# A change to a kernel

A Trainium2 kernel in Tile. Each change is traced through the code before it is run; then its result is given, and at the end why.

## The inputs

From the reference program:

~~~python
D_MODEL = 2048
BATCH = 1
SEQ = 512
DEPTH = 1
N_MIXERS = 4
Q_BLOCK = 128
EPS = 1e-6
FOX_HEADS = 16
FOX_HEAD_DIM = D_MODEL // FOX_HEADS
LRU_WIDTH = 2688
LRU_BLOCKS = 16
LRU_BLOCK_DIM = LRU_WIDTH // LRU_BLOCKS
CONV_WIDTH = 4
LRU_C = 8.0
SB_HEADS = 16
SB_HEAD_DIM = D_MODEL // SB_HEADS
MLSTM_HEADS = 4
MLSTM_QK_DIM = D_MODEL // 2 // MLSTM_HEADS
MLSTM_V_DIM = D_MODEL // MLSTM_HEADS
MLSTM_CHUNK = 64
MLSTM_M_INIT = -1e30
D_FF = 4 * D_MODEL
kernel_name = 'interleaved_fox_rglru_stickbreak_mlstm_trunk'
_drawn_inputs = setup_inputs
def setup_inputs(seed: int = 0) -> dict:
    key = jax.random.key(seed)
    ks = jax.random.split(key, 24)
    n0, n1, n2, n3 = _n_of(0), _n_of(1), _n_of(2), _n_of(3)
    D, W, NB, bd = D_MODEL, LRU_WIDTH, LRU_BLOCKS, LRU_BLOCK_DIM
    x = jax.random.normal(ks[0], (BATCH, SEQ, D), jnp.float32)
    norm_g = 1.0 + 0.02 * jax.random.normal(ks[1], (DEPTH, 4, D), jnp.float32)
    mlp_w1 = _dense(ks[2], (DEPTH, D, D_FF), D)
    mlp_w2 = _dense(ks[3], (DEPTH, D_FF, D), D_FF)
    fox_w_in = _dense(ks[4], (n0, D, 3 * D + FOX_HEADS), D)
    fox_b_f = 3.0 + 0.1 * jax.random.normal(ks[5], (n0, FOX_HEADS), jnp.float32)
    fox_w_out = _dense(ks[6], (n0, D, D), D)
    lru_w_in = _dense(ks[7], (n1, D, 2 * W), D)
    lru_conv_w = _dense(ks[8], (n1, CONV_WIDTH, W), CONV_WIDTH)
    lru_conv_b = 0.01 * jax.random.normal(ks[9], (n1, W), jnp.float32)
    lru_w_r = _dense(ks[10], (n1, NB, bd, bd), bd)
    lru_b_r = 0.01 * jax.random.normal(ks[11], (n1, W), jnp.float32)
    lru_w_i = _dense(ks[12], (n1, NB, bd, bd), bd)
    lru_b_i = 0.01 * jax.random.normal(ks[13], (n1, W), jnp.float32)
    a_c = jax.random.uniform(ks[14], (n1, W), jnp.float32, minval=0.9, maxval=0.999)
    p = a_c ** (1.0 / LRU_C)
    lru_lambda = jnp.log(p) - jnp.log1p(-p)
    lru_w_out = _dense(ks[15], (n1, W, D), W)
    sb_w_in = _dense(ks[16], (n2, D, 3 * D), D)
    sb_w_out = _dense(ks[17], (n2, D, D), D)
    mlstm_w_in = _dense(ks[18], (n3, D, 3 * D + 2 * MLSTM_HEADS), D)
    mlstm_b_if = jnp.stack([-1.0 + 0.1 * jax.random.normal(ks[19], (n3, MLSTM_HEADS), jnp.float32),
                            3.0 + 0.1 * jax.random.normal(ks[20], (n3, MLSTM_HEADS), jnp.float32)], axis=1)
    mlstm_head_g = 1.0 + 0.02 * jax.random.normal(ks[21], (n3, D), jnp.float32)
    mlstm_w_out = _dense(ks[22], (n3, D, D), D)
    return {'x': x, 'norm_g': norm_g, 'mlp_w1': mlp_w1, 'mlp_w2': mlp_w2,
            'fox_w_in': fox_w_in, 'fox_b_f': fox_b_f, 'fox_w_out': fox_w_out,
            'lru_w_in': lru_w_in, 'lru_conv_w': lru_conv_w, 'lru_conv_b': lru_conv_b,
            'lru_w_r': lru_w_r, 'lru_b_r': lru_b_r, 'lru_w_i': lru_w_i, 'lru_b_i': lru_b_i,
            'lru_lambda': lru_lambda, 'lru_w_out': lru_w_out,
            'sb_w_in': sb_w_in, 'sb_w_out': sb_w_out,
            'mlstm_w_in': mlstm_w_in, 'mlstm_b_if': mlstm_b_if, 'mlstm_head_g': mlstm_head_g,
            'mlstm_w_out': mlstm_w_out}
def setup_inputs(seed=0):
    import zlib
    import numpy as np
    out = dict(_drawn_inputs(seed))
    spreads = {}
    factors = {}
    for name, (base, spread) in spreads.items():
        noise = np.random.default_rng([zlib.crc32(name.encode()), seed]).standard_normal(out[name].shape)
        drawn = base * np.exp(spread * noise) if base else spread * noise
        out[name] = __import__('jax').numpy.asarray(drawn.astype(out[name].dtype))
    for name, factor in factors.items():
        out[name] = (out[name] * factor).astype(out[name].dtype)
    return out
~~~

## The kernel

This version passes the check below. Parts that the changes do not touch are left out, as marked.

~~~python
import math
from contextlib import ExitStack
import concourse.bass as bass
import concourse.tile as tile
from concourse import mybir
from concourse.masks import make_identity
from concourse._compat import with_exitstack
F32 = mybir.dt.float32
F32R = mybir.dt.float32r
AF = mybir.ActivationFunctionType
ALU = mybir.AluOpType
AX = mybir.AxisListType
P = 128
S = 512
D = 2048
H = 16
DFF = 8192
KT = D // P
FT = DFF // P
# ... lines 20 to 46 stand in the diff
            if between:
                between(i)
            nc.sync.dma_start(raw[:, c], src[:, c])
            nc.scalar.copy(hi[:, c], raw[:, c])
            nc.vector.tensor_tensor(out=lo[:, c], in0=raw[:, c], in1=f32(hi[:, c]), op=ALU.subtract)
        return hi, lo
    def mm3(o, a, b, start, stop):
        nc.tensor.matmul(o, a[0], b[0], start=start, stop=False)
        nc.tensor.matmul(o, a[0], b[1], start=False, stop=False)
# ... lines 56 to 63 stand in the diff
        nc.vector.tensor_scalar(out=s, in0=s, scalar1=0.25 / D, scalar2=0.25 * EPS, op0=ALU.mult, op1=ALU.add)
        return s
    def rsqrt_mean(r, last, part, pool, n, name):
        v = pool.tile([P, n], F32, tag=f"rs_v{n}", name=f"v_{name}", bufs=2)
        y = pool.tile([P, n], F32, tag=f"rs_y{n}", name=f"y_{name}", bufs=2)
        nc.vector.scalar_tensor_tensor(out=v, in0=last, scalar=0.25 / D, in1=part, op0=ALU.mult, op1=ALU.add)
        if n == 1:
            nc.scalar.activation(y, last, AF.Sqrt, bias=part, scale=0.25 / D)
        else:
            nc.scalar.activation(y, v, AF.Sqrt)
        nc.vector.reciprocal(r, y)
        nc.vector.tensor_tensor(out=v, in0=v, in1=r, op=ALU.mult)
        nc.vector.tensor_tensor(out=v, in0=v, in1=y, op=ALU.add)
        nc.vector.reciprocal(r, v)
    def to_row(col, pool, name):
        ps = psum_att(f"row_{name}")
        for t in range(TT):
            dg = pool.tile([P, P], F32, tag="dg", name=f"dg_{name}_{t}", bufs=2)
            nc.vector.tensor_scalar(out=dg, in0=ident, scalar1=col[:, t:t + 1], scalar2=None, op0=ALU.mult)
            nc.tensor.matmul(ps[:, t * P:(t + 1) * P], ones, dg, start=True, stop=True)
        return ps
    ones = cpool.tile([P, P], F32, name="ones")
    nc.vector.memset(ones, 1.0)
    gc = cpool.tile([P, 2, KT], F32, name="gc")
    nc.scalar.dma_start(gc, gcol)
    bft = cpool.tile([H, 1], F32, name="bft")
# ... lines 90 to 97 stand in the diff
        nc.scalar.activation(t, ones[:, 0:1], AF.Sqrt)
    load_sqrt()
    warm = psum_att("warm")
    for i in range(WARM):
        nc.tensor.matmul(warm[:, 0:P], ones, ones, start=True, stop=True)
# ... lines 103 to 109 stand in the diff
        rq = vp.tile([P, S], F32, name="rq")
        cum = vp.tile([H, S], F32, name="cum")
        xg = []
        def v_units(g, before=None):
            pv = [psum_acc(f"pv_{g}_{t}") for t in range(TT)]
            def unit(kb):
                def go():
                    if before:
                        w = load_split(wv[g, kb], f"v{g}_{kb}", 2, lambda i: before(2 * kb + i))
                    else:
                        w = load_split(wv[g, kb], f"v{g}_{kb}")
                    for kk in range(2):
                        k = 2 * kb + kk
                        b = [z[:, kk * 512:(kk + 1) * 512] for z in w]
                        for t in range(TT):
                            a = [z[:, t * P:(t + 1) * P] for z in xg[k]]
                            mm3(pv[t], a, b, k == 0, k == KT - 1)
                return go
# ... lines 128 to 135 stand in the diff
                    vs.append((vh, vl))
                v32 = vp.tile([P, 512], F32, tag="v32", name=f"v32_{g}")
                nc.scalar.activation(v32, pv[TT - 1], AF.Copy, scale=r0col[:, TT - 1:TT])
                return vs, v32
            return [unit(kb) for kb in range(8)], evac
        with ExitStack() as st:
            sp = st.enter_context(tc.tile_pool(name="sp", bufs=2))
# ... lines 143 to 145 left out
            def prep_x(k):
                xr = sp.tile([P, S], F32, tag="xr", name=f"xr_{k}", bufs=4)
                nc.sync.dma_start(xr, xT[:, k, :])
                ah, al = act_pair()
# ... lines 150 to 160 left out
                else:
                    sq = sp.tile([P, S], F32, tag="sq", name=f"sq_{k}")
# ... lines 163 to 193 left out
            nc.vector.tensor_scalar(out=u, in0=e, scalar1=1.0, scalar2=None, op0=ALU.add)
            lnu = small("lnu")
            nc.scalar.activation(lnu, u, AF.Ln)
            nc.vector.scalar_tensor_tensor(out=e, in0=u, scalar=-1.0, in1=e, op0=ALU.add, op1=ALU.subtract)
            nc.vector.tensor_tensor(out=lnu, in0=lnu, in1=e, op=ALU.subtract)
            nc.vector.scalar_tensor_tensor(out=z, in0=z, scalar=0.0, in1=lnu, op0=ALU.min, op1=ALU.subtract)
# ... lines 200 to 206 stand in the diff
                def go():
                    src = wq if which == "q" else wk
                    if hb == 0:
                        res["p" + which] = psum_acc(f"p{which}_{h}")
                    ps = res["p" + which]
                    w = load_split(src[h, :, hb * 1024:(hb + 1) * 1024], f"{which}{h}_{hb}")
                    for kk in range(8):
                        k = hb * 8 + kk
                        a = [zz[:, kk * P:(kk + 1) * P] for zz in w]
# ... lines 216 to 223 stand in the diff
                        res[which] = (th, tl)
                        res[which + "32"] = t
                return go
            return [unit("q", 0), unit("q", 1), unit("k", 0), unit("k", 1)], res
        def attention(h, res, vs, v32):
            hl = h % 4
            lg, pts = [], []
            def scores():
# ... lines 232 to 235 left out
                for i in range(TT):
                    n = (i + 1) * P
                    ps = psum_att(f"s_{h}_{i}")
# ... lines 239 to 253 left out
            def turn():
                for j in range(TT):
                    n = S - j * P
                    ps = psum_att(f"t_{h}_{j}")
                    for i in range(j, TT):
                        nc.tensor.transpose(ps[:, (i - j) * P:(i - j + 1) * P], lg[i][:, j * P:(j + 1) * P], ident)
                    if j == TT - 1:
                        t = ap_.tile([P, P], F32, tag="pt3", name=f"pt3_{h}")
# ... lines 262 to 269 stand in the diff
            def values():
                ps = psum_att(f"o_{h}")
                c = slice(hl * P, (hl + 1) * P)
# ... lines 273 to 281 stand in the diff
            units, res = proj(h)
            if h % 4 == 0 and h > 0:
                vu, evac_v = v_units(h // 4)
                for n, u in enumerate(vu):
# ... lines 286 to 294 left out
            for n, u in enumerate(units):
# ... lines 296 to 300 left out
                elif pending and n == 3:
                    pending[2]()
                elif h == 0 and n == 2:
                    pcc = psum_att("pcc")
                    for t in range(TT):
                        nc.tensor.transpose(pcc[:, t * H:(t + 1) * H], cum[:, t * P:(t + 1) * P], ident[:H, :H])
                    nc.vector.tensor_copy(ccol, pcc[:, 0:TT * H].rearrange("p (t h) -> p t h", t=TT))
# ... lines 308 to 316 stand in the diff
            w = load_split(wo[c, kb], f"o{c}_{kb}")
            for kk in range(2):
                h = 2 * kb + kk
                if o_hl[h] is None:
                    split_o(h)
                b = [zz[:, kk * 512:(kk + 1) * 512] for zz in w]
                for t in ts:
                    mm3(py[t], [zz[:, t * P:(t + 1) * P] for zz in o_hl[h]], b, h == 0, h == H - 1)
        for kb in range(8):
            out_unit(py0, 0, kb)
            if kb == 0:
                pending[0]()
            elif kb == 2:
                pending[1]()
# ... lines 331 to 550 stand in the diff
    from concourse.bass_utils import run_bass_kernel_spmd
    a = {n: np.asarray(v) for n, v in inputs.items()}
    x = a["x"][0]
    w_in = a["fox_w_in"][0]
    def by_column(w):
        n = w.shape[1] // P
# ... lines 557 to 563 stand in the diff
        "wq": by_column(w_in[:, :D]),
        "wk": by_column(w_in[:, D:2 * D]),
# ... lines 566 to 573 stand in the diff
    }
    arrays = {n: np.ascontiguousarray(v) for n, v in arrays.items()}
    nc = bacc.Bacc("TRN2", target_bir_lowering=False, num_devices=1)
    aps = {n: nc.dram_tensor(f"in_{n}", v.shape, mybir.dt.from_np(v.dtype), kind="ExternalInput").ap() for n, v in arrays.items()}
    out = nc.dram_tensor("out_y", (S, D), F32, kind="ExternalOutput").ap()
    with tile.TileContext(nc) as tc:
        fox_layer(tc, *aps.values(), out)
    r = run_bass_kernel_spmd(nc, [{f"in_{n}": v for n, v in arrays.items()}], core_ids=[0])
    return r.results[0]["out_y"].reshape(1, S, D)
~~~

## The check

Each version is built for the chip and then run in the instruction-level simulator with its race detector on. The run must end, and the outputs must be finite and agree with the reference within bounds. A version can fail by a data race, a semaphore race, a deadlock, NaN or inf, wrong values, a read of memory that it has not written, or a refusal by the build. The simulator fills memory that was never written with NaN and refuses most reads of bytes that still belong to an earlier tile. Tile gives a tile its slot at its first write; tiles of one tag take their slots in the order in which the code first writes them, while other ready work may be reordered; a deadlock over slots is found when the kernel is built. The race detector takes semaphore waits and drains, with what follows from them, as order. Queue order serves between TensorE's matmuls and transposes, except in the row-tile case below; on another engine it does not order a compute instruction's write after an earlier compute instruction's read, whatever the distance. It also counts as data races, when nothing orders them, two engines on one PSUM bank and 32-partition quadrant, reads included; two matmuls from different row tiles of one tiling mode into one bank and quadrant; and two Pool instructions in which different Q7 cores both read or both write the same 16 partitions, the cores being counted from each operand's start partition. A wait on an engine's compute instruction covers its earlier compute instructions. Most reads of SBUF or PSUM bytes last written under another tensor's name are refused, padding included.

## Change 1, to the kernel above

~~~diff
--- before.py
+++ after.py
@@ -20,27 +20,44 @@
 TT = S // P
 NC = D // 512
 NPLACE = KT + 2
+SLOT = 7 * 256
+NRING = 8
+WBASE = NRING * 2 * SLOT
+NCOL = WBASE + 4 * SLOT
+ABASE = NPLACE * 1024
+NPAIR = FT // 2
+NSTR = NPAIR - 2
+CHUNK = 6
 WARM = 9
 EPS = 1e-6
 NEG = -3.0e38
 @with_exitstack
-def fox_layer(ctx, tc, xT, x, wq, wk, wv, wf, wo, w1, w2, gcol, grow, bf, out):
+def fox_layer(ctx, tc, xT, x, wq, wk, wv, wf, wo, w1p, w1s, w2s, w2p, gcol, grow, bf, out):
     nc = tc.nc
-    wpool = ctx.enter_context(tc.tile_pool(name="wpool", bufs=4))
     cpool = ctx.enter_context(tc.tile_pool(name="cpool", bufs=1))
+    wpool = ctx.enter_context(tc.tile_pool(name="wpool", bufs=3))
     ps_acc = ctx.enter_context(tc.tile_pool(name="ps_acc", bufs=4, space=bass.MemoryType.PSUM))
     ps_att = ctx.enter_context(tc.tile_pool(name="ps_att", bufs=4, space=bass.MemoryType.PSUM))
     dpool = ctx.enter_context(tc.tile_pool(name="dpool", bufs=1, space=bass.MemoryType.DRAM))
+    opr = cpool.tile([P, NCOL], F32R, name="opr")
     def psum_acc(name):
         return ps_acc.tile([P, 512], F32, tag="acc", name=name)
     def psum_att(name):
         return ps_att.tile([P, 512], F32, tag="att", name=name)
+    bank = [0]
+    def psum(name):
+        bank[0] += 1
+        return psum_acc(name) if bank[0] % 8 in (1, 2, 3, 4) else psum_att(name)
     def f32(ap):
         return ap.bitcast(F32)
+    def raw_tile(name):
+        return wpool.tile([P, 2048], F32, tag="raw", name=name)
+    wplace = [-1]
     def load_split(src, name, pieces=1, between=None):
-        raw = wpool.tile([P, 1024], F32, tag="raw", name=f"raw_{name}", bufs=3)
-        hi = wpool.tile([P, 1024], F32R, tag="whi", name=f"whi_{name}")
-        lo = wpool.tile([P, 1024], F32R, tag="wlo", name=f"wlo_{name}")
+        wplace[0] += 1
+        at = WBASE + wplace[0] % 3 * 2048
+        raw = raw_tile(f"raw_{name}")
+        hi, lo = opr[:, at:at + 1024], opr[:, at + 1024:at + 2048]
         n = 1024 // pieces
         for i in range(pieces):
             c = slice(i * n, (i + 1) * n)
@@ -56,8 +73,10 @@
         nc.tensor.matmul(o, a[1], b[0], start=False, stop=stop)
     def act_pair():
         place[0] += 1
-        i = place[0] % NPLACE
-        return acth[:, i, :], actl[:, i, :]
+        i = place[0] % NPLACE * 1024
+        return opr[:, i:i + 512], opr[:, i + 512:i + 1024]
+    def att_op(at, n):
+        return opr[:, ABASE + at:ABASE + at + n], opr[:, ABASE + at + n:ABASE + at + 2 * n]
     def part_mean(ssq, n, pool, name):
         s = pool.tile([P, n], F32, tag=f"pm_{n}", name=f"s_{name}", bufs=2)
         nc.vector.tensor_reduce(s, ssq, axis=AX.X, op=ALU.add)
@@ -90,8 +109,6 @@
     nc.gpsimd.dma_start(bft, bf)
     ident = cpool.tile([P, P], F32, name="ident")
     make_identity(nc, ident)
-    acth = cpool.tile([P, NPLACE, 512], F32R, name="acth")
-    actl = cpool.tile([P, NPLACE, 512], F32R, name="actl")
     place = [-1]
     def load_sqrt():
         t = cpool.tile([P, 1], F32, tag="sqt", name="sqt")
@@ -103,7 +120,7 @@
     r0col = cpool.tile([P, TT], F32, name="r0col")
     ccol = cpool.tile([P, TT, H], F32, name="ccol")
     cumd = dpool.tile([H, S], F32, name="cumd")
-    vpool = ctx.enter_context(tc.tile_pool(name="vpool", bufs=1))
+    od = dpool.tile([H, P, S], F32, name="od")
     with ExitStack() as att:
         vp = att.enter_context(tc.tile_pool(name="vp", bufs=1))
         rrow = vp.tile([P, S], F32, name="rrow")
@@ -128,8 +145,7 @@
             def evac():
                 vs = []
                 for t in range(TT):
-                    vh = vp.tile([P, 512], F32R, tag=f"vh{t}", name=f"vh_{g}_{t}")
-                    vl = vp.tile([P, 512], F32R, tag=f"vl{t}", name=f"vl_{g}_{t}")
+                    vh, vl = att_op(1024 * t, 512)
                     r = r0col[:, t:t + 1]
                     nc.scalar.activation(vh, pv[t], AF.Copy, scale=r)
                     nc.vector.scalar_tensor_tensor(out=vl, in0=pv[t], scalar=r, in1=f32(vh), op0=ALU.mult, op1=ALU.subtract)
@@ -200,7 +216,6 @@
             nc.vector.tensor_tensor_scan(out=cum, data0=ones[:H, 0:1].to_broadcast([H, S]), data1=z, initial=0.0, op0=ALU.mult, op1=ALU.add)
             nc.gpsimd.dma_start(cumd, cum)
         ap_ = att.enter_context(tc.tile_pool(name="ap_", bufs=1))
-        att32 = [None] * H
         def proj(h):
             res = {}
             def unit(which, hb):
@@ -216,8 +231,7 @@
                         mm3(ps, a, xg[k], k == 0, k == KT - 1)
                     if hb == 1:
                         t = ap_.tile([P, S], F32, tag=which + "32", name=f"{which}32_{h}")
-                        th = ap_.tile([P, S], F32R, tag=which + "h", name=f"{which}h_{h}")
-                        tl = ap_.tile([P, S], F32R, tag=which + "l", name=f"{which}l_{h}")
+                        th, tl = att_op(4096 if which == "q" else 5120, S)
                         nc.vector.tensor_tensor(out=t, in0=ps, in1=rq if which == "q" else rrow, op=ALU.mult)
                         nc.scalar.copy(th, t)
                         nc.vector.tensor_tensor(out=tl, in0=t, in1=f32(th), op=ALU.subtract)
@@ -262,8 +276,7 @@
                         nc.scalar.copy(t, ps[:, :n])
                         pts.append(t)
                     else:
-                        th = ap_.tile([P, n], F32R, tag=f"pth{j}", name=f"pth_{h}_{j}")
-                        tl = ap_.tile([P, n], F32R, tag=f"ptl{j}", name=f"ptl_{h}_{j}")
+                        th, tl = att_op(6144 + (0, 1024, 1792)[j], n)
                         nc.scalar.copy(th, ps[:, :n])
                         nc.vector.tensor_tensor(out=tl, in0=ps[:, :n], in1=f32(th), op=ALU.subtract)
                         pts.append((th, tl))
@@ -273,9 +286,9 @@
                 for j in range(TT - 1):
                     mm3(ps[:, j * P:], [vv[:, c] for vv in vs[j]], pts[j], j == 0, False)
                 nc.tensor.matmul(ps[:, (TT - 1) * P:], v32[:, c], pts[TT - 1], start=False, stop=True)
-                o = vpool.tile([P, S], F32, tag="yg", name=f"o32_{h}", bufs=H)
+                o = ap_.tile([P, S], F32, tag="o32", name=f"o32_{h}", bufs=4)
                 nc.scalar.copy(o, ps)
-                att32[h] = o
+                nc.sync.dma_start(od[h], o)
             return scores, turn, values
         pending = None
         for h in range(H):
@@ -308,9 +321,11 @@
             pending = attention(h, res, *vcur)
         o_hl = [None] * H
         def split_o(h):
+            o = ap_.tile([P, S], F32, tag="o32", name=f"o_{h}", bufs=4)
+            nc.sync.dma_start(o, od[h])
             ah, al = act_pair()
-            nc.scalar.copy(ah, att32[h])
-            nc.vector.tensor_tensor(out=al, in0=att32[h], in1=f32(ah), op=ALU.subtract)
+            nc.scalar.copy(ah, o)
+            nc.vector.tensor_tensor(out=al, in0=o, in1=f32(ah), op=ALU.subtract)
             o_hl[h] = (ah, al)
         py0 = [psum_acc(f"py_0_{t}") for t in range(TT)]
         def out_unit(py, c, kb, ts=range(TT)):
@@ -331,220 +346,346 @@
             elif kb == 4:
                 pending[2]()
                 load_sqrt()
-    mp = ctx.enter_context(tc.tile_pool(name="mp", bufs=1, reuse_waits="tile"))
-    g1b = mp.tile([P, D], F32, tag="gb", name="g1b")
-    nc.gpsimd.dma_start(g1b, grow[0, :].partition_broadcast(P))
+    AOF = [1, 6, 0, 4, 3, 5, 2]
+    def t8_combine(z):
+        nc.vector.tensor_tensor(out=z[:, 4:6], in0=z[:, 1:3], in1=z[:, 0:1].to_broadcast([P, 2, 256]), op=ALU.add)
+        nc.vector.scalar_tensor_tensor(out=z[:, 6], in0=z[:, 4], scalar=-1.0, in1=z[:, 2], op0=ALU.mult, op1=ALU.subtract)
+        nc.vector.tensor_tensor(out=z[:, 7], in0=z[:, 3], in1=z[:, 6], op=ALU.subtract)
+    def split7(z, at):
+        hi, lo = slots(at, 7), slots(at + SLOT, 7)
+        nc.scalar.copy(hi, z[:, 1:8])
+        nc.vector.tensor_tensor(out=lo, in0=z[:, 1:8], in1=f32(hi), op=ALU.subtract)
+        return hi, lo
+    def slots(at, n):
+        return opr[:, at:at + n * 256].rearrange("p (n c) -> p n c", c=256)
+    tplace = [0]
+    def load_seven(src, name):
+        raw = raw_tile(f"raw_{name}").rearrange("p (n c) -> p n c", c=256)
+        nc.sync.dma_start(raw[:, 0:4], src)
+        t8_combine(raw)
+        tplace[0] += 1
+        return split7(raw, WBASE + tplace[0] % 2 * 2 * SLOT)
+    def mm3b(o, a, b, start, stop):
+        nc.tensor.matmul(o, a[0], b[0], start=start, stop=False, skip_group_check=True)
+        nc.tensor.matmul(o, a[0], b[1], start=False, stop=False, skip_group_check=True)
+        nc.tensor.matmul(o, a[1], b[0], start=False, stop=stop, skip_group_check=True)
+    RA = 8 * 10 * 256
+    def xop(p, i):
+        if i < 2:
+            at, step = RA + p * 1024 + i * 256, 512
+        else:
+            at, step = p * 2560 + (i - 2) * 256, 1280
+        return opr[:, at:at + 256], opr[:, at + step:at + step + 256]
     ssq = cpool.tile([P, TT, NC], F32, name="ssq")
-    yg, xt = {}, {}
-    def evac_y(py, c, ts):
-        cs = slice(c * 512, (c + 1) * 512)
-        for t in ts:
-            junk = mp.tile([P, 512], F32, tag="junk", name=f"jy_{c}_{t}", bufs=2)
-            nc.scalar.activation(junk, py[t], AF.Square, accum_out=ssq[:, t, c:c + 1])
-            y = vpool.tile([P, 512], F32, tag="yg", name=f"yg_{c}_{t}", bufs=16)
-            nc.vector.tensor_tensor(out=y, in0=py[t], in1=g1b[:, cs], op=ALU.mult)
-            yg[t, c] = y
-    def load_x(c):
+    ssx = cpool.tile([P, TT, NC], F32, name="ssx")
+    r1 = cpool.tile([P, TT], F32, name="r1")
+    r2 = cpool.tile([P, TT], F32, name="r2")
+    x2d = dpool.tile([P, TT, D], F32, name="x2d")
+    hd = dpool.tile([NPAIR, P, 1024], F32, name="hd")
+    md = dpool.tile([4, P, 7, 512], F32, name="md")
+    halves = [range(0, TT // 2), range(TT // 2, TT)]
+    ph = []
+    with ExitStack() as trs:
+        tr = trs.enter_context(tc.tile_pool(name="tr", bufs=1, reuse_waits="tile"))
+        ybig = {}
+        for t in (2, 3, 0, 1):
+            for cc in range(2):
+                ybig[t, cc] = tr.tile([P, 1024], F32, tag=f"yg{t}", name=f"yg_{t}_{cc}", bufs=2)
+        yg = {(t, c): ybig[t, c // 2][:, c % 2 * 512:(c % 2 + 1) * 512] for t in range(TT) for c in range(NC)}
+        g1 = {}
+        def load_g1(c):
+            g1[c] = tr.tile([P, 512], F32, tag="g1", name=f"g1_{c}", bufs=2)
+            nc.gpsimd.dma_start(g1[c], grow[0, c * 512:(c + 1) * 512].partition_broadcast(P))
+        def evac_y(py, c, ts):
+            for t in ts:
+                nc.vector.tensor_tensor(out=yg[t, c], in0=py[t], in1=g1[c], op=ALU.mult)
+                nc.scalar.activation(py[t], py[t], AF.Square, accum_out=ssq[:, t, c:c + 1])
+        def norm1(hf):
+            ts = slice(2 * hf, 2 * hf + 2)
+            rsqrt_mean(r1[:, ts], ssq[:, ts, NC - 1], part1[:, ts], cpool, 2, f"r1_{hf}")
+        def residual(hf, c, on_pool):
+            for t in halves[hf]:
+                xx = tr.tile([P, 512], F32, tag="xt", name=f"xt_{c}_{t}", bufs=2)
+                cs = slice(c * 512, (c + 1) * 512)
+                nc.gpsimd.dma_start(xx, x[t * P:(t + 1) * P, cs])
+                y, r = yg[t, c], r1[:, t:t + 1]
+                if on_pool:
+                    nc.gpsimd.tensor_scalar(out=y, in0=y, scalar1=r, scalar2=None, op0=ALU.mult)
+                    nc.gpsimd.tensor_tensor(out=y, in0=y, in1=xx, op=ALU.add)
+                else:
+                    nc.vector.scalar_tensor_tensor(out=y, in0=y, scalar=r, in1=xx, op0=ALU.mult, op1=ALU.add)
+                nc.sync.dma_start(x2d[:, t, cs], y)
+                nc.scalar.activation(xx, y, AF.Square, accum_out=ssx[:, t, c:c + 1])
+        def norm2(hf):
+            ts = slice(2 * hf, 2 * hf + 2)
+            part = part_mean(ssx[:, ts, 0:NC - 1], 2, cpool, f"r2_{hf}")
+            rsqrt_mean(r2[:, ts], ssx[:, ts, NC - 1], part, cpool, 2, f"r2_{hf}")
+            for c in (0, 2, 1, 3):
+                for t in halves[hf]:
+                    nc.scalar.activation(yg[t, c], yg[t, c], AF.Copy, scale=r2[:, t:t + 1])
+        def turn(hf, p):
+            ps = psum_att(f"xT_{hf}_{p}")
+            for i, k in enumerate((p + 8, p)):
+                for n, t in enumerate(halves[hf]):
+                    nc.tensor.transpose(ps[:, 256 * i + n * P:256 * i + (n + 1) * P], yg[t, k // 4][:, k % 4 * P:(k % 4 + 1) * P], ident)
+            if hf == 0:
+                for i, k in enumerate((p + 8, p)):
+                    hi, lo = xop(p, i)
+                    g = gc[:, 1, k:k + 1]
+                    src = ps[:, 256 * i:256 * (i + 1)]
+                    nc.scalar.activation(hi, src, AF.Copy, scale=g)
+                    nc.vector.scalar_tensor_tensor(out=lo, in0=src, scalar=g, in1=f32(hi), op0=ALU.mult, op1=ALU.subtract)
+                return None
+            x4 = tr.tile([P, 1024], F32, tag="yg0", name=f"x4_{p}", bufs=2)
+            for i, k in enumerate((p + 8, p)):
+                nc.scalar.activation(x4[:, 512 + 256 * i:768 + 256 * i], ps[:, 256 * i:256 * (i + 1)], AF.Copy, scale=gc[:, 1, k:k + 1])
+            at = p * 2560
+            nc.scalar.copy(opr[:, at:at + 512], x4[:, 512:1024])
+            nc.vector.tensor_tensor(out=opr[:, at + 1280:at + 1792], in0=x4[:, 512:1024], in1=f32(opr[:, at:at + 512]), op=ALU.subtract)
+            return x4
+        def mix(p, x4):
+            at = RA + p * 1024
+            z = x4.rearrange("p (n c) -> p n c", c=256)
+            nc.vector.tensor_tensor(out=x4[:, 0:512], in0=f32(opr[:, at:at + 512]), in1=f32(opr[:, at + 512:at + 1024]), op=ALU.add)
+            m4 = tr.tile([P, 1024], F32, tag="yg1", name=f"m4_{p}", bufs=2)
+            m = m4.rearrange("p (n c) -> p n c", c=256)
+            nc.vector.tensor_tensor(out=m[:, 0:2], in0=z[:, 1:3], in1=z[:, 3:4].to_broadcast([P, 2, 256]), op=ALU.subtract)
+            nc.vector.tensor_tensor(out=m[:, 2], in0=m[:, 1], in1=z[:, 1], op=ALU.add)
+            nc.vector.tensor_tensor(out=m[:, 3], in0=z[:, 0], in1=m[:, 2], op=ALU.subtract)
+            return m4
+        def split_mix(p, m4):
+            hi, lo = opr[:, p * 2560 + 256:p * 2560 + 1280], opr[:, p * 2560 + 1536:p * 2560 + 2560]
+            nc.scalar.copy(hi, m4)
+            nc.vector.tensor_tensor(out=lo, in0=m4, in1=f32(hi), op=ALU.subtract)
+        load_g1(0)
+        evac_y(py0, 0, range(TT))
+        for c in range(1, NC - 1):
+            load_g1(c)
+            py = [psum_acc(f"py_{c}_{t}") for t in range(TT)]
+            for kb in range(8):
+                out_unit(py, c, kb)
+            evac_y(py, c, range(TT))
+        part1 = part_mean(ssq[:, :, 0:NC - 1], TT, cpool, "r1")
+        load_g1(NC - 1)
+        py = [psum_acc(f"py_{NC - 1}_{t}") for t in range(TT)]
+        for hf in range(2):
+            for kb in range(8):
+                out_unit(py, NC - 1, kb, halves[hf])
+                if hf == 1:
+                    if kb == 0:
+                        norm1(0)
+                        for c in range(NC):
+                            residual(0, c, c % 2 == 1)
+                        norm2(0)
+                    if kb >= 6:
+                        for p in range(4 * kb - 24, 4 * kb - 20):
+                            turn(0, p)
+            evac_y(py, NC - 1, halves[hf])
+        ph = [psum_acc(f"ph_{f}") for f in range(4)]
+        def plain(hf, p):
+            w = load_split(w1p[p], f"a{hf}_{p}")
+            cols = slice(256 * hf, 256 * (hf + 1))
+            for kh in range(2):
+                if hf == 0:
+                    b = xop(p, 1 - kh)
+                else:
+                    at = p * 2560 + (256 if kh == 0 else 0)
+                    b = opr[:, at:at + 256], opr[:, at + 1280:at + 1536]
+                for f in range(4):
+                    a = [zz[:, kh * 512 + f * P:kh * 512 + (f + 1) * P] for zz in w]
+                    mm3(ph[f][:, cols], a, b, p == 0 and kh == 0, p == 7 and kh == 1)
+        for p in range(8):
+            plain(0, p)
+            if p == 0:
+                norm1(1)
+                for c in range(NC):
+                    residual(1, c, c == 1)
+                norm2(1)
+        x4, m4 = {}, {}
+        for p in range(3):
+            x4[p] = turn(1, p)
+            if p < 2:
+                m4[p] = mix(p, x4[p])
+        for p in range(8):
+            plain(1, p)
+            split_mix(p, m4[p])
+            if p + 2 < 8:
+                m4[p + 2] = mix(p + 2, x4[p + 2])
+            if p + 3 < 8:
+                x4[p + 3] = turn(1, p + 3)
+    with ExitStack() as w1s_:
+        w1pool = w1s_.enter_context(tc.tile_pool(name="w1pool", bufs=2, reuse_waits="tile"))
+        def square(h4, src, n):
+            if src is not None:
+                nc.scalar.activation(h4, src, AF.Relu)
+            nc.scalar.activation(h4, h4, AF.Square)
+            nc.gpsimd.dma_start(hd[n], h4)
+        for n in range(2):
+            h4 = w1pool.tile([P, 1024], F32, tag="h4", name=f"h4_{n}")
+            for fh in range(2):
+                for hf, i in enumerate(((2, 0), (1, 3))[fh]):
+                    nc.scalar.activation(h4[:, i * 256:(i + 1) * 256], ph[2 * n + fh][:, hf * 256:(hf + 1) * 256], AF.Relu)
+            square(h4, None, n)
+        WHERE = [(0, 0), (3, 1), (1, 1), (0, 1), (2, 0), (1, 0), (3, 0)]
+        FIRST = {0: 0, 1: 2, 2: 4, 3: 1}
+        def evac_seven(b, n):
+            ev = w1pool.tile([P, 7, 256], F32, tag="ev", name=f"ev_{n}")
+            s1 = w1pool.tile([P, 1, 256], F32, tag="s1", name=f"s1_{n}")
+            h4 = w1pool.tile([P, 1024], F32, tag="h4", name=f"h4_{n}")
+            two = [z.rearrange("p (n c) -> p n c", c=256) for z in b]
+            nc.scalar.copy(s1[:, 0], b[0][:, 0:256])
+            nc.vector.tensor_tensor(out=ev[:, 0:6:5], in0=two[1], in1=s1.to_broadcast([P, 2, 256]), op=ALU.add)
+            nc.vector.tensor_tensor(out=ev[:, 1], in0=b[2][:, 0:256], in1=ev[:, 0], op=ALU.add)
+            nc.vector.scalar_tensor_tensor(out=ev[:, 2:7:4], in0=two[0][:, 1:2].to_broadcast([P, 2, 256]), scalar=-1.0, in1=ev[:, 0:2],
+                                           op0=ALU.mult, op1=ALU.subtract)
+            nc.vector.tensor_tensor(out=ev[:, 3:5], in0=two[3], in1=ev[:, 1:3], op=ALU.add)
+            square(h4, ev[:, 3:7].rearrange("p n c -> p (n c)"), n)
+        for n in range(2, NPAIR):
+            b = [(psum_acc if n % 2 else psum_att)(f"ps_{n}_{i}") for i in range(4)]
+            for g in range(4):
+                w = load_seven(w1s[n - 2, g], f"a{n}_{g}")
+                for j in range(7):
+                    bi, part = WHERE[j]
+                    for kk in range(2):
+                        p = 2 * g + kk
+                        mm3b(b[bi][:, part * 256:(part + 1) * 256], [zz[:, j, kk * P:(kk + 1) * P] for zz in w], xop(p, AOF[j]),
+                             p == 0 and FIRST[bi] == j, p == 7)
+            evac_seven(b, n)
+    def load_h(pool, n):
+        h8 = pool.tile([P, 8, 256], F32, tag="h8", name=f"h8_{n}", bufs=2)
+        nc.gpsimd.dma_start(h8[:, 0:4], hd[n].rearrange("p (n c) -> p n c", c=256))
+        nc.vector.tensor_tensor(out=h8[:, 4:6], in0=h8[:, 2:4], in1=h8[:, 0:1].to_broadcast([P, 2, 256]), op=ALU.subtract)
+        nc.vector.tensor_tensor(out=h8[:, 6], in0=h8[:, 5], in1=h8[:, 2], op=ALU.add)
+        nc.vector.tensor_tensor(out=h8[:, 7], in0=h8[:, 1], in1=h8[:, 6], op=ALU.subtract)
+        return split7(h8, n % NRING * 2 * SLOT)
+    NCHUNK = NSTR // CHUNK
+    hops = {}
+    bank[0] = 4
+    wlast, hlast = {}, {}
+    def last_w(i):
+        raw = raw_tile(f"raw_z{i}")
+        nc.sync.dma_start(raw[:, 0:1024], w2p[i // 2, i % 2])
+        hi, lo = opr[:, i * 2048:i * 2048 + 1024], opr[:, i * 2048 + 1024:i * 2048 + 2048]
+        nc.scalar.copy(hi, raw[:, 0:1024])
+        nc.vector.tensor_tensor(out=lo, in0=raw[:, 0:1024], in1=f32(hi), op=ALU.subtract)
+        for kk in range(2):
+            wlast[i // 2, 2 * (i % 2) + kk] = [z[:, kk * 512:(kk + 1) * 512] for z in (hi, lo)]
+    with ExitStack() as w2s_:
+        w2pool = w2s_.enter_context(tc.tile_pool(name="w2pool", bufs=2, reuse_waits="tile"))
+        def last_h(i):
+            n = NSTR + i
+            raw = w2pool.tile([P, 2048], F32, tag="h8", name=f"hz_{i}", bufs=2)
+            nc.gpsimd.dma_start(raw[:, 0:1024], hd[n])
+            at = 6 * 2 * SLOT + i * 2048
+            hi, lo = opr[:, at:at + 1024], opr[:, at + 1024:at + 2048]
+            nc.scalar.copy(hi, raw[:, 0:1024])
+            nc.vector.tensor_tensor(out=lo, in0=raw[:, 0:1024], in1=f32(hi), op=ALU.subtract)
+            for fh in range(2):
+                for hf, m in enumerate(((2, 0), (1, 3))[fh]):
+                    hlast[2 * i + fh, hf] = [z[:, m * 256:(m + 1) * 256] for z in (hi, lo)]
+        def want(n):
+            if n < NSTR:
+                hops[n] = load_h(w2pool, n)
+        for n in range(3):
+            want(n)
+        for ci in range(NCHUNK):
+            n0 = ci * CHUNK
+            for cp in range(4):
+                po = []
+                for k in range(CHUNK):
+                    n = n0 + k
+                    w = load_seven(w2s[n, cp], f"b{n}_{cp}")
+                    for j in range(7):
+                        if k == 0:
+                            po.append(psum(f"po_{ci}_{cp}_{j}"))
+                        for t in range(2):
+                            mm3b(po[j][:, t * 256:(t + 1) * 256], [zz[:, AOF[j], t * P:(t + 1) * P] for zz in hops[n]], [zz[:, j] for zz in w],
+                                 k == 0 and t == 0, k == CHUNK - 1)
+                    if ci == 0 and cp == 0 and k < 3:
+                        want(n + 3)
+                    elif ci > 0 and cp == 0 and k in (0, 2):
+                        want(n0 + 4 + k // 2)
+                    if cp in (1, 2) and k == 2:
+                        want(n0 + CHUNK + cp - 1)
+                    if cp == 3 and k in (2, 4):
+                        want(n0 + CHUNK + 1 + k // 2)
+                    if ci == NCHUNK - 1:
+                        if cp in (1, 2) and k == 2:
+                            last_h(cp - 1)
+                        if cp == 3 and k > 0:
+                            for i in range((k - 1) * 8 // 5, k * 8 // 5):
+                                last_w(i)
+                for j in range(7):
+                    st = w2pool.tile([P, 512], F32, tag="st", name=f"st_{ci}_{cp}_{j}", bufs=4)
+                    nc.scalar.copy(st, po[j])
+                    if ci == 0:
+                        nc.gpsimd.dma_start(md[cp, :, j], st)
+                    else:
+                        nc.gpsimd.dma_start(md[cp, :, j], st, accum_op=ALU.add)
+    with ExitStack() as es_:
+        ep = es_.enter_context(tc.tile_pool(name="ep", bufs=1, reuse_waits="tile"))
+        acc = [ep.tile([P, TT, 2, 256], F32, tag=f"acc{cp}", name=f"acc{cp}") for cp in range(4)]
+        g3b = ep.tile([P, 2, 4, 256], F32, tag="g3", name="g3b")
+        nc.gpsimd.dma_start(g3b.rearrange("p a b c -> p (a b c)"), grow[1, :].partition_broadcast(P))
+        def gather(cp):
+            ma = raw_tile(f"ma_{cp}").rearrange("p (n c) -> p n c", c=512)
+            mb = raw_tile(f"mb_{cp}").rearrange("p (n c) -> p n c", c=512)
+            nc.sync.dma_start(ma, md[cp, :, 0:4])
+            nc.sync.dma_start(mb[:, 0:3], md[cp, :, 4:7])
+            p1, p3, p2, p5 = [ma[:, i] for i in range(4)]
+            p7, p6, p4 = [mb[:, i] for i in range(3)]
+            def two(z):
+                return z.rearrange("p (t c) -> p t c", c=256)
+            def y(hf, ch):
+                return acc[cp][:, 2 * hf:2 * hf + 2, ch]
+            nc.vector.tensor_tensor(out=p6, in0=p1, in1=p6, op=ALU.add)
+            nc.vector.tensor_tensor(out=y(0, 0), in0=two(p1), in1=two(p2), op=ALU.add)
+            nc.vector.tensor_tensor(out=p3, in0=p3, in1=p5, op=ALU.subtract)
+            nc.vector.tensor_tensor(out=y(0, 1), in0=two(p3), in1=two(p6), op=ALU.subtract)
+            nc.vector.tensor_tensor(out=p7, in0=p6, in1=p7, op=ALU.add)
+            nc.vector.tensor_tensor(out=y(1, 0), in0=two(p7), in1=two(p4), op=ALU.add)
+            nc.vector.scalar_tensor_tensor(out=y(1, 1), in0=two(p5), scalar=-1.0, in1=two(p7), op0=ALU.mult, op1=ALU.subtract)
+        for cp in range(4):
+            gather(cp)
+        r3 = cpool.tile([P, TT], F32, name="r3")
+        ssq3 = cpool.tile([P, TT, 5], F32, name="ssq3")
+        x2 = {}
+        def reload(t):
+            x2[t] = raw_tile(f"x2_{t}")
+            nc.sync.dma_start(x2[t], x2d[:, t])
+        for t in range(TT - 1):
+            reload(t)
         for t in range(TT):
-            xx = mp.tile([P, 512], F32, tag="xt", name=f"xt_{c}_{t}", bufs=16)
-            nc.gpsimd.dma_start(xx, x[t * P:(t + 1) * P, c * 512:(c + 1) * 512])
-            xt[t, c] = xx
-    load_x(0)
-    evac_y(py0, 0, range(TT))
-    for c in range(1, NC - 1):
-        load_x(c)
-        py = [psum_acc(f"py_{c}_{t}") for t in range(TT)]
-        for kb in range(8):
-            out_unit(py, c, kb)
-        evac_y(py, c, range(TT))
-    load_x(NC - 1)
-    r1 = cpool.tile([P, TT], F32, name="r1")
-    x2d = dpool.tile([P, TT, D], F32, name="x2d")
-    xg2 = [act_pair() for _ in range(KT)]
-    part1 = part_mean(ssq[:, :, 0:NC - 1], TT, cpool, "r1")
-    halves = [range(0, TT // 2), range(TT // 2, TT)]
-    def norm1(hf):
-        ts = slice(2 * hf, 2 * hf + 2)
-        rsqrt_mean(r1[:, ts], ssq[:, ts, NC - 1], part1[:, ts], cpool, 2, f"r1_{hf}")
-    def residual(hf, c, on_pool):
-        for t in halves[hf]:
-            y, r = yg[t, c], r1[:, t:t + 1]
-            if on_pool:
-                nc.gpsimd.tensor_scalar(out=y, in0=y, scalar1=r, scalar2=None, op0=ALU.mult)
-                nc.gpsimd.tensor_tensor(out=xt[t, c], in0=y, in1=xt[t, c], op=ALU.add)
-            else:
-                nc.vector.scalar_tensor_tensor(out=xt[t, c], in0=y, scalar=r, in1=xt[t, c], op0=ALU.mult, op1=ALU.add)
-    def turn_pair(hf, p):
-        ps = psum_att(f"xT_{hf}_{p}")
-        cols = slice(256 * hf, 256 * (hf + 1))
-        for i in range(2):
-            kk = 2 * (p % 2) + i
-            for n, t in enumerate(halves[hf]):
-                nc.tensor.transpose(ps[:, 256 * i + n * P:256 * i + (n + 1) * P], xt[t, p // 2][:, kk * P:(kk + 1) * P], ident)
-        for i in range(2):
-            k = 2 * p + i
-            ah, al = xg2[k]
-            g = gc[:, 1, k:k + 1]
-            src = ps[:, 256 * i:256 * (i + 1)]
-            nc.scalar.activation(ah[:, cols], src, AF.Copy, scale=g)
-            nc.vector.scalar_tensor_tensor(out=al[:, cols], in0=src, scalar=g, in1=f32(ah[:, cols]), op0=ALU.mult, op1=ALU.subtract)
-    py = [psum_acc(f"py_{NC - 1}_{t}") for t in range(TT)]
-    pair = 0
-    for hf in range(2):
-        for kb in range(8):
-            out_unit(py, NC - 1, kb, halves[hf])
-            if hf == 1:
-                if kb == 0:
-                    norm1(0)
-                    for c in range(NC):
-                        residual(0, c, c >= 2)
-                while pair < 8 and kb >= 2 + pair * 6 // 8:
-                    turn_pair(0, pair)
-                    pair += 1
-        evac_y(py, NC - 1, halves[hf])
-    r2 = cpool.tile([P, TT], F32, name="r2")
-    r2row = mp.tile([P, S], F32, name="r2row")
-    def squares(c):
-        for t in range(TT):
-            junk = mp.tile([P, 512], F32, tag="junk", name=f"jx_{c}_{t}", bufs=2)
-            nc.scalar.activation(junk, xt[t, c], AF.Square, accum_out=ssq[:, t, c:c + 1])
-    NCH = FT // 4
-    def w1_block(ci, f, hb):
-        return load_split(w1[4 * ci + f, :, hb * 1024:(hb + 1) * 1024], f"a{ci}_{f}_{hb}")
-    def w1_mm(ps, w, hb, cols=slice(0, S), between=None):
-        for kk in range(8):
-            k = hb * 8 + kk
-            mm3(ps[:, cols], [zz[:, kk * P:(kk + 1) * P] for zz in w], [zz[:, cols] for zz in xg2[k]], k == 0, k == KT - 1)
-            if between:
-                between(k)
-    def w1_evac(ps, ci, f):
-        a = mp.tile([P, S], F32, tag="junk", name=f"a_{ci}_{f}", bufs=2)
-        sq = mp.tile([P, S], F32, tag="sqh", name=f"sqh_{ci}_{f}", bufs=2)
-        hh = mp.tile([P, S], F32R, tag="xt", name=f"hh_{ci}_{f}", bufs=16)
-        hl = mp.tile([P, S], F32R, tag="xt", name=f"hl_{ci}_{f}", bufs=16)
-        nc.vector.scalar_tensor_tensor(out=a, in0=ps, scalar=0.0, in1=r2row, op0=ALU.max, op1=ALU.mult)
-        nc.scalar.activation(sq, a, AF.Square)
-        nc.scalar.copy(hh, sq)
-        nc.vector.tensor_tensor(out=hl, in0=sq, in1=f32(hh), op=ALU.subtract)
-        return hh, hl
-    def w1_tile(ci, f):
-        ps = psum_acc(f"ph_{ci}_{f}")
-        for hb in range(2):
-            w1_mm(ps, w1_block(ci, f, hb), hb)
-        return ps
-    def w1_chunk(ci):
-        return [w1_evac(w1_tile(ci, f), ci, f) for f in range(4)]
-    def first_chunk():
-        ph = [psum_acc(f"ph_0_{f}") for f in range(2)]
-        early, late = slice(0, 256), slice(256, 512)
-        w = {}
-        def turn_late(k):
-            if k % 2 == 1:
-                turn_pair(1, k // 2)
-        for f in range(2):
-            for hb in range(2):
-                w[f, hb] = w1_block(0, f, hb)
-                if f == 0 and hb == 0:
-                    norm1(1)
-                    for c in range(NC):
-                        residual(1, c, c == 3)
-                w1_mm(ph[f], w[f, hb], hb, early, turn_late if f == 1 else None)
-        for f in range(2):
-            for hb in range(2):
-                w1_mm(ph[f], w[f, hb], hb, late)
-                squares(2 * f + hb)
-        for c in range(NC):
-            for t in range(TT):
-                nc.sync.dma_start(x2d[:, t, c * 512:(c + 1) * 512], xt[t, c])
-        part2 = part_mean(ssq[:, :, 0:NC - 1], TT, cpool, "r2")
-        rsqrt_mean(r2, ssq[:, :, NC - 1], part2, cpool, TT, "r2")
-        ph.append(w1_tile(0, 2))
-        nc.scalar.copy(r2row, to_row(r2, mp, "r2"))
-        hs = [w1_evac(ph[f], 0, f) for f in range(3)]
-        hs.append(w1_evac(w1_tile(0, 3), 0, 3))
-        return hs
-    acc = {}
-    def w2_chunk(ci, hs):
-        for c in range(NC):
-            po = [psum_att(f"po_{ci}_{c}_{t}") for t in range(TT)]
-            for kb in range(2):
-                w = load_split(w2[ci, c, kb], f"b{ci}_{c}_{kb}")
-                for t in range(TT):
-                    for kk in range(2):
-                        f = 2 * kb + kk
-                        mm3(po[t], [zz[:, t * P:(t + 1) * P] for zz in hs[f]], [zz[:, kk * 512:(kk + 1) * 512] for zz in w], f == 0, f == 3)
-            for t in range(TT):
-                if ci == 0:
-                    acc[t, c] = vpool.tile([P, 512], F32, tag="yg", name=f"acc_{c}_{t}", bufs=16)
-                    nc.vector.tensor_copy(acc[t, c], po[t])
+            pieces = [(cp, 0, 2) for cp in range(4)] if t < TT - 1 else [(cp, 0, 2) for cp in range(3)] + [(3, 0, 1), (3, 1, 2)]
+            n = len(pieces)
+            ys = []
+            for i, (cp, c0, c1) in enumerate(pieces):
+                w = (c1 - c0) * 256
+                po = psum(f"pz_{t}_{i}")
+                for f in range(4):
+                    a = [zz[:, t % 2 * P:(t % 2 + 1) * P] for zz in hlast[f, t // 2]]
+                    mm3(po[:, :w], a, [zz[:, c0 * 256:c1 * 256] for zz in wlast[cp, f]], f == 0, f == 3)
+                pv = po[:, :w].rearrange("p (n c) -> p n c", c=256)
+                y = acc[cp][:, t, c0:c1]
+                nc.vector.tensor_tensor(out=y, in0=pv, in1=y, op=ALU.add)
+                nc.scalar.activation(pv, y, AF.Square, accum_out=ssq3[:, t, i:i + 1])
+                g = g3b[:, c0:c1, cp]
+                if i < n - 1:
+                    nc.gpsimd.tensor_tensor(out=y, in0=y, in1=g, op=ALU.mult)
                 else:
-                    nc.vector.tensor_tensor(out=acc[t, c], in0=po[t], in1=acc[t, c], op=ALU.add)
-    prev = first_chunk()
-    for ci in range(1, NCH):
-        cur = w1_chunk(ci)
-        w2_chunk(ci - 1, prev)
-        prev = cur
-    g3b = mp.tile([P, D], F32, tag="gb", name="g3b")
-    nc.gpsimd.dma_start(g3b, grow[1, :].partition_broadcast(P))
-    wlast = {}
-    for c in range(NC):
-        for kb in range(2):
-            raw = wpool.tile([P, 1024], F32, tag="raw", name=f"raw_z{c}_{kb}", bufs=3)
-            nc.sync.dma_start(raw, w2[NCH - 1, c, kb])
-            for kk in range(2):
-                hi, lo = act_pair()
-                r = raw[:, kk * 512:(kk + 1) * 512]
-                nc.scalar.copy(hi, r)
-                nc.vector.tensor_tensor(out=lo, in0=r, in1=f32(hi), op=ALU.subtract)
-                wlast[2 * kb + kk, c] = (hi, lo)
-    r3 = cpool.tile([P, TT], F32, name="r3")
-    x2 = {}
-    def reload(t):
-        for hc in range(2):
-            cs = slice(hc * 1024, (hc + 1) * 1024)
-            if t % 3 == 0:
-                xx = wpool.tile([P, 1024], F32, tag="raw", name=f"x2_{t}_{hc}", bufs=3)
-                nc.sync.dma_start(xx, x2d[:, t, cs])
-                both = [xx[:, :512], xx[:, 512:]]
-            else:
-                both = [mp.tile([P, 512], F32, tag="xt", name=f"x2_{t}_{2 * hc + i}", bufs=16) for i in range(2)]
-                for i in range(2):
-                    nc.sync.dma_start(both[i], x2d[:, t, (2 * hc + i) * 512:(2 * hc + i + 1) * 512])
-            x2[t, 2 * hc], x2[t, 2 * hc + 1] = both
-    for t in range(TT - 1):
-        reload(t)
-    ssq3 = cpool.tile([P, TT, NC + 1], F32, name="ssq3")
-    for t in range(TT):
-        tp = slice(t * P, (t + 1) * P)
-        pieces = [(c, 0, 512) for c in range(NC)] if t < TT - 1 else [(c, 0, 512) for c in range(NC - 1)] + [(NC - 1, 0, 256), (NC - 1, 256, 512)]
-        n = len(pieces)
-        ys = []
-        for i, (c, c0, c1) in enumerate(pieces):
-            w = c1 - c0
-            po = psum_att(f"pz_{t}_{i}")
-            for f in range(4):
-                mm3(po[:, :w], [zz[:, tp] for zz in prev[f]], [zz[:, c0:c1] for zz in wlast[f, c]], f == 0, f == 3)
-            y = acc[t, c][:, c0:c1]
-            g = g3b[:, c * 512 + c0:c * 512 + c1]
-            nc.vector.tensor_tensor(out=y, in0=po[:, :w], in1=y, op=ALU.add)
-            junk = mp.tile([P, 512], F32, tag="junk", name=f"jz_{t}_{i}", bufs=2)
-            nc.scalar.activation(junk[:, :w], y, AF.Square, accum_out=ssq3[:, t, i:i + 1])
-            if i < n - 1:
-                nc.gpsimd.tensor_tensor(out=y, in0=y, in1=g, op=ALU.mult)
-            else:
-                z = mp.tile([P, 512], F32, tag="sqh", name=f"z_{t}", bufs=2)
-                nc.vector.tensor_tensor(out=z[:, :w], in0=y, in1=g, op=ALU.mult)
-                y = z[:, :w]
-            ys.append(y)
-            if i == n - 2:
-                part3 = part_mean(ssq3[:, t:t + 1, 0:n - 1], 1, cpool, f"r3_{t}")
-        r = r3[:, t:t + 1]
-        rsqrt_mean(r, ssq3[:, t, n - 1:n], part3, cpool, 1, f"r3_{t}")
-        for (c, c0, c1), y in reversed(list(zip(pieces, ys))):
-            nc.vector.scalar_tensor_tensor(out=y, in0=y, scalar=r, in1=x2[t, c][:, c0:c1], op0=ALU.mult, op1=ALU.add)
-            nc.sync.dma_start(out[tp, c * 512 + c0:c * 512 + c1], y)
-        if t == 0:
-            reload(TT - 1)
+                    nc.vector.tensor_tensor(out=y, in0=y, in1=g, op=ALU.mult)
+                if i == n - 2:
+                    part3 = part_mean(ssq3[:, t:t + 1, 0:n - 1], 1, cpool, f"r3_{t}")
+            r = r3[:, t:t + 1]
+            rsqrt_mean(r, ssq3[:, t, n - 1:n], part3, cpool, 1, f"r3_{t}")
+            o4 = out[t * P:(t + 1) * P, :].rearrange("p (a b c) -> p a b c", a=2, b=4)
+            x4 = x2[t].rearrange("p (a b c) -> p a b c", a=2, b=4)
+            for cp, c0, c1 in reversed(pieces):
+                y = acc[cp][:, t, c0:c1]
+                nc.vector.scalar_tensor_tensor(out=y, in0=y, scalar=r, in1=x4[:, c0:c1, cp], op0=ALU.mult, op1=ALU.add)
+                nc.sync.dma_start(o4[:, c0:c1, cp], y)
+            if t == 0:
+                reload(TT - 1)
 def kernel(**inputs):
     import numpy as np
     import concourse.bacc as bacc
@@ -557,7 +698,10 @@
         return w.reshape(KT, P, n, P).transpose(2, 1, 0, 3).reshape(n, P, KT * P)
     def by_row(w, n):
         return w.reshape(n, 2, P, NC, 512).transpose(3, 0, 2, 1, 4).reshape(NC, n, P, 1024)
+    def by_sevens(w):
+        return w.reshape(w.shape[:3] + (4, 256))[:, :, :, [1, 0, 3, 2]]
     g = a["norm_g"][0]
+    w1, w2 = a["mlp_w1"][0], a["mlp_w2"][0]
     arrays = {
         "xT": x.reshape(S, KT, P).transpose(2, 1, 0),
         "x": x,
@@ -566,8 +710,10 @@
         "wv": by_row(w_in[:, 2 * D:3 * D], KT // 2),
         "wf": w_in[:, 3 * D:].reshape(KT, P, H).transpose(1, 0, 2),
         "wo": by_row(a["fox_w_out"][0], KT // 2),
-        "w1": by_column(a["mlp_w1"][0]),
-        "w2": by_row(a["mlp_w2"][0], FT // 2).reshape(NC, FT // 4, 2, P, 1024).transpose(1, 0, 2, 3, 4),
+        "w1p": w1[:, :512].reshape(2, 8, P, 512).transpose(1, 2, 0, 3).reshape(8, P, 1024),
+        "w1s": by_sevens(w1.reshape(2, 4, 2, P, NPAIR, 2, P).transpose(4, 1, 3, 0, 5, 2, 6)[2:]),
+        "w2s": by_sevens(w2.reshape(NPAIR, 2, P, 2, 4, 256).transpose(0, 4, 2, 1, 3, 5)[:NSTR]),
+        "w2p": w2[NSTR * 256:].reshape(2, 2, P, 2, 4, 256).transpose(4, 0, 2, 1, 3, 5).reshape(4, 2, P, 1024),
         "gcol": np.stack([g[0], g[2]]).reshape(2, KT, P).transpose(2, 0, 1),
         "grow": np.stack([g[1], g[3]]),
         "bf": a["fox_b_f"][0].reshape(H, 1),
~~~

### Trace

1. Hunks in order.
 - Constants: `SLOT`=1792, `WBASE`=28672, `NCOL`=35840, `ABASE`=18432, `NPAIR`=32, `NSTR`=30.
 - `cpool` opens before `wpool`; one F32R tile `opr` replaces `acth`/`actl`, the `whi`/`wlo` tags and the attention F32R tags. `raw` becomes [P,2048], three slots.
 - Head outputs go through DRAM tile `od` instead of `att32`; `vpool` goes.
 - The tail is rewritten: norms in `tr`, 7-product W1 in `w1pool`, W2 in `w2pool` with accumulating DMAs into `md`, an epilogue in `ep`.
 - Host arrays become `w1p`, `w1s`, `w2s`, `w2p`.

2. Map of `opr` in attention. `act_pair` uses 18·1024 columns, 0..18431. `att_op`: V takes four times 1024, to 4096; q at 4096, k at 5120; pth at 6144, 7168 and 7936, the last ending at 8448, so column 26880 < 28672. `load_split` uses WBASE + {0,2048,4096}, ending at 34816 < 35840. Nothing overlaps.

3. Does a manual place get overwritten while a later-coded read still needs the old value? V, q, k and pth places were single-slot tags before, so reuse comes at the same points in code. The weight ring falls from four places to three, but printed users (`v_units`, `proj`, `out_unit`, `plain`) consume `w` inside the same call. The old holder of four blocks, `first_chunk`, is removed. Hardware order on these ranges is Tile's dependency tracking within one tile, as for slices of `acth`.

4. `od`: `values` does `nc.sync.dma_start(od[h], o)`; `split_o` reads it back. Head 15's `values` runs after kb=4 and its `split_o` at kb=7, so the write is coded first. All 16 splits happen in `out_unit(py0, 0, kb)`, before `att` closes `ap_`.

5. Space. `opr` is 143360 B and `raw` 24576 B, together 167936. `tr`: yg 4·2·4096=32768, g1 4096, xt 4096; total 208896. `ep`: acc 32768 + g3 8192, also 208896. Visible `cpool` smalls, at 32 B granularity: ones 512, ident 512, gc 128, bft/sqt/r0col 96, ccol 256, ssq+ssx 128, r1/r2/r3 96, ssq3 96, pm tags 192, rs tags 256; that is 2272. Sum 211168 against about 212,800 (about 208 KiB), about 1,600 B free. During `sp`, old weights+acts+vpool+V were 45056+73728+32768+16384=167936, exactly the new 167936. It fits on the printed lines.

6. `evac_y`: VectorE reads `py[t]`, then ScalarE squares in place into PSUM as fp32; legal, and one bank is serialised by Tile. `norm1(0)` reads ssq for t=0,1 after `evac_y(py, 3, halves[0])`. `ssx` columns 0..3 are all written by `residual` before `norm2`.

7. `tr` tags. `x4_0` (tag yg0) needs yg_0_0 and yg_0_1 free: their last readers, `turn(0, 0..7)`, sit at kb 6 and 7, earlier. x4_2 needs x4_0, whose last reader `mix(0)` is coded before. m4_2 comes after `split_mix(0)`. No slot cycle.

8. `xop`. RA=20480; p=7 ends at 28672=WBASE. The other five operands fill p·2560..+2560, ending at 20480. `turn(0,p)` therefore writes outside the o_hl places (below 18432) that the last `out_unit` still reads. `plain(1,p)` reads k=p from +256, and `split_mix(p)` overwrites that only afterwards. `plain(1,·)` starts again in the same bank with start=True: per the Trainium skill's PSUM page this clears bits, not data, and the hf=0 columns are already complete.

9. Algebra of W1. z0..z3 = A21, A11, A22, A12 (`[1,0,3,2]` of kh·2+fh). z4=A11+A21, z5=A21+A22, z6=−(A11+A21+A22), z7=A12−z6. Activation operands 0..6: B21, B11, B22, B11−B12, B22−B12, T2=B22−B12+B11, B21−T2. With `AOF` this is Winograd's form with A's second row negated: products P1,P4,P2,P7,P5,P6,P3. Evacuation: ev0=P1+P6, ev5=P1+P2=C11, ev1=ev0+P5, ev2=−(P7+ev0), ev6=−(P7+ev1)=C22, ev3=P3+ev1=C12, ev4=P4+ev2=C21. Both signs come out. The order C12,C21,C11,C22 matches the plain pairs' `((2, 0), (1, 3))`.

10. Do two products sharing a bank spoil each other's accumulation? `FIRST` names the earliest j of each bank: b0 j0, b3 j1, b1 j2, b2 j4. Only that matmul at p=0 has start; later products in the bank find clear bits at their columns and overwrite, the skill's first idiom. For `po`, start is at k=0,t=0 only, and t=1 uses the other 256 columns. Closed. Every VectorE step in `evac_seven` has a single PSUM input (`s1` is copied out first).

11. W2 operands: h8 z0..z3 = h(fh0,hf1), h(fh1,hf0), h(fh0,hf0), h(fh1,hf1), giving slots equal to the seven `xop` roles; the weights match step 9 with ch for fh. `gather`: p6=P1+P6; y(0,0)=P1+P2; y(0,1)=P4−P7−p6; p7=p6+P5; y(1,0)=p7+P3; y(1,1)=−P7−p7. Same results as step 9.

12. Ring of eight. ci=0: n=3,4,5 wanted at k=0,1,2; 6 and 7 go to free slots; 8 (slot 0) after cp=3,k=2, when n=0's last read at k=0 is past; 9 (slot 1) at k=4, n=1 past. ci=1: 10 and 11 at cp=0, k=0 and 2, used at k=4 and 5. Last chunk, n=24..29, is in slots 0..5; `last_h` writes 21504..25599, in slots 6 and 7, dead. `last_w` at cp=3: after k=1 writes to 2048 of 7168 free, k=2 to 6144 of 10752, k=3 to 8192 of 14336, k=4 to 12288 of 17920, k=5 to 16384 of 21504. Always behind the readers.

13. PSUM slots in W2: seven `po` tiles over eight banks, `psum` alternating four acc and four att; a next-cp tile waits for a copy coded earlier. No cycle.

14. `md`: ci=0 plain write, then `accum_op=ALU.add` from GpSimd, the engine the skill's DMA page requires. That page warns that an accumulate beside another access to the same bytes loses data unless the earlier semaphore is waited on. Each write of `md[cp, :, j]` is to a Tile DRAM tile, so write-after-write gets a wait; `gather`'s reads likewise. Every (cp,j) gets its initial write in ci=0.

15. Epilogue. w2p's layout [cp,pair,P,fh,ch,256] gives `wlast[cp, 2·pair+fh]`; `hlast[f, t//2]` matches. Output column is ch·1024+cp·256+c, consistent in `g3b`, `o4` and `x4`. `reload(3)` follows the reads of x2_0. ssq3 has five columns for the last t's five pieces. mb's fourth block is unwritten and unread.

16. Weighing: no wrong index, dead read or slot cycle was found. The riskiest new access is the repeated accumulating DMA into `md`, closed by Tile's dependency on the same DRAM tile; the tight space total follows, closed at about 1,600 B spare, though some lines are left out. Extra rounding from the seven-product form stays small with hi/lo splitting and fp32 sums. The forecast is a pass.

Verdict before the run: it passes the check (chance of passing: 77 in 100).

### Result

The version passed the check. It also gave the right result on a Trainium2 chip.

## Why change 1 passed

A near version deadlocked:

~~~text
DeadlockException: Deadlock detected!
Tile m4_0_6232 (needed by I-6233, InstTensorTensor from kernel.py::453) is waiting for a slot of tag 'yg0' of pool 'tr' (bufs=4); all of that tag's slots are held by x4_0_6168, x4_1_6178, x4_2_6188, x4_3_6226.
Tile raw_a2_2_6643 (needed by I-6644, InstDMACopy from kernel.py::364) is waiting for a slot of tag 'raw' of pool 'wpool' (bufs=3); all of that tag's slots are held by raw_a1_7_6488, raw_a2_0_6545, raw_a2_1_6594.
If the tiles on a line above must be live at the same time, raise bufs= for their tag or give some of them another tag.
  line 720, in kernel: with tile.TileContext(nc) as tc:
~~~

From that version to this one:

~~~diff
--- before.py
+++ after.py
@@ -391,6 +391,5 @@
         for t in (2, 3, 0, 1):
             for cc in range(2):
-                tag = "yg1" if t >= 2 else "yg0"
-                ybig[t, cc] = tr.tile([P, 1024], F32, tag=tag, name=f"yg_{t}_{cc}", bufs=4)
+                ybig[t, cc] = tr.tile([P, 1024], F32, tag=f"yg{t}", name=f"yg_{t}_{cc}", bufs=2)
         yg = {(t, c): ybig[t, c // 2][:, c % 2 * 512:(c % 2 + 1) * 512] for t in range(TT) for c in range(NC)}
         g1 = {}
@@ -438,5 +437,5 @@
                     nc.vector.scalar_tensor_tensor(out=lo, in0=src, scalar=g, in1=f32(hi), op0=ALU.mult, op1=ALU.subtract)
                 return None
-            x4 = tr.tile([P, 1024], F32, tag="yg0", name=f"x4_{p}", bufs=4)
+            x4 = tr.tile([P, 1024], F32, tag="yg0", name=f"x4_{p}", bufs=2)
             for i, k in enumerate((p + 8, p)):
                 nc.scalar.activation(x4[:, 512 + 256 * i:768 + 256 * i], ps[:, 256 * i:256 * (i + 1)], AF.Copy, scale=gc[:, 1, k:k + 1])
@@ -449,9 +448,11 @@
             z = x4.rearrange("p (n c) -> p n c", c=256)
             nc.vector.tensor_tensor(out=x4[:, 0:512], in0=f32(opr[:, at:at + 512]), in1=f32(opr[:, at + 512:at + 1024]), op=ALU.add)
-            m4 = tr.tile([P, 1024], F32, tag="yg0", name=f"m4_{p}", bufs=4)
+            m4 = tr.tile([P, 1024], F32, tag="yg1", name=f"m4_{p}", bufs=2)
             m = m4.rearrange("p (n c) -> p n c", c=256)
             nc.vector.tensor_tensor(out=m[:, 0:2], in0=z[:, 1:3], in1=z[:, 3:4].to_broadcast([P, 2, 256]), op=ALU.subtract)
             nc.vector.tensor_tensor(out=m[:, 2], in0=m[:, 1], in1=z[:, 1], op=ALU.add)
             nc.vector.tensor_tensor(out=m[:, 3], in0=z[:, 0], in1=m[:, 2], op=ALU.subtract)
+            return m4
+        def split_mix(p, m4):
             hi, lo = opr[:, p * 2560 + 256:p * 2560 + 1280], opr[:, p * 2560 + 1536:p * 2560 + 2560]
             nc.scalar.copy(hi, m4)
@@ -501,12 +502,16 @@
                     residual(1, c, c == 1)
                 norm2(1)
-        x4 = {}
+        x4, m4 = {}, {}
         for p in range(3):
             x4[p] = turn(1, p)
+            if p < 2:
+                m4[p] = mix(p, x4[p])
         for p in range(8):
             plain(1, p)
+            split_mix(p, m4[p])
+            if p + 2 < 8:
+                m4[p + 2] = mix(p + 2, x4[p + 2])
             if p + 3 < 8:
                 x4[p + 3] = turn(1, p + 3)
-            mix(p, x4[p])
     with ExitStack() as w1s_:
         w1pool = w1s_.enter_context(tc.tile_pool(name="w1pool", bufs=2, reuse_waits="tile"))
~~~

The slots of `tr` could most easily have broken, where the tiles `x4` and `m4` reuse the `yg` tags.

In the near version `x4` and `m4` both drew on `yg0` with `bufs=4`. `x4[p + 3] = turn(1, p + 3)` stood before `mix(p, x4[p])`, so `x4_0` to `x4_3` took all four slots before `m4_0` was first written. `x4_0` could be freed only after `mix(0)`, whose first write into `m4_0` itself needed a slot. The message prints exactly that ring: `m4_0_6232` waits while the four `x4` tiles hold `yg0`. Its second line, about `raw`, is likely a consequence.

This version puts `m4` on `tag="yg1"`, so an `m4` never waits for an `x4` slot. `mix(0)` and `mix(1)` stand in the prologue, so `x4_2` finds `x4_0` already read. In the loop `split_mix(p, m4[p])` precedes `mix(p + 2, ...)`, and `turn(1, p + 3)` follows `mix(p + 1)`. Two slots per tag suffice; the old `yg` tiles of t=0 and t=1 were last read in `turn(0, p)`.

The rule comes from the message and the settled order of first writes: when all of a tag's slots are held, at least one of them must be released without depending on a later-written tile of the same tag.

The trace in hindsight. Step 7 decided it: it pairs new tiles with earlier readers, the check that the near version fails, though it omits that `m4_0` and `m4_1` inherit the `yg1` slots, one each. Its words "needs yg_0_0 and yg_0_1 free" are false: `x4_0` takes one of the two `yg0` slots, and `x4_1` the other. Step 16 names `md` as riskiest; the near version's failure was over slots. The recounts of steps 2, 5, 8 and 12 hold (26880, 211168 with about 1,600 spare, 28672, 16384 of 21504). The pass settles the doubts of steps 5, where some lines that may hold further tiles are left out, and 14, where the wait between accumulating DMAs was inferred, as far as the simulator goes; the right result on the chip comes from a run there.

To carry over. When tiles of two kinds share a pool tag, walk their first writes in code order and check that the last reader of the tile giving up the slot is coded earlier and needs no slot of that full tag itself.
